# A change to a kernel

A Trainium2 kernel in raw Bass. Each change is traced through the code before it is run; then its result is given, and at the end why.

## The inputs

From the reference program:

~~~python
D_MODEL = 1024
BATCH = 1
SEQ = 512
DEPTH = 2
CHUNK = 64
Q_BLOCK = 128
HEAD_DIM = 64
HEADS_FOX = 6
HEADS_SB = 5
HEADS_DSA = 5
IDX_HEADS = 8
IDX_DIM = 64
DSA_TOPK_MAX = 256
D_FF = 4 * D_MODEL
PLE_DIM = 256
ROPE_THETA = 10000.0
LN_EPS = 1e-5
N_BRANCH = 3
NEG = -1e30
DEEPNORM_ALPHA = (2 * DEPTH) ** 0.25
DEEPNORM_BETA = (8 * DEPTH) ** -0.25
W_FOX = HEADS_FOX * HEAD_DIM
W_SB = HEADS_SB * HEAD_DIM
W_DSA = HEADS_DSA * HEAD_DIM
IN_SPLITS = (W_FOX, W_FOX, W_FOX, HEADS_FOX,
             W_SB, W_SB, W_SB,
             W_DSA, HEAD_DIM, HEAD_DIM,
             IDX_HEADS * IDX_DIM, IDX_DIM, IDX_HEADS,
             N_BRANCH * D_MODEL)
C_IN = sum(IN_SPLITS)
D_NSA = 512
D_LRU = 512
D_CONV = 512
D_MIX = D_NSA + D_LRU + D_CONV
N_HEADS = D_NSA // HEAD_DIM
N_KV = 2
N_REP = N_HEADS // N_KV
KV_W = N_KV * HEAD_DIM
L_CMP = 32
S_CMP = 16
CMP_HIDDEN = 256
L_SLC = 64
K_SEL = 16
WINDOW = 512
LRU_BLOCKS = 8
LRU_BLOCK_W = D_LRU // LRU_BLOCKS
LRU_CONV = 4
def setup_inputs(seed=0):
    out = dict(first_inputs(seed))
    for name, value in second_inputs(seed + 1).items():
        if name != "x":
            out[name + "_2"] = value
    return out
def setup_inputs(seed=0):
    import zlib
    import numpy as np
    out = dict(_drawn_inputs(seed))
    spreads = {}
    factors = {'b_forget': 2.748,
     'norm_g_2': 3.154,
     'b_gate_2': 22.011,
     'cmp_pos_2': 8.0,
     'lru_b_a_2': 25.983,
     'lru_b_i_2': 8.0,
     'conv_dw_b_2': 5.063,
     'conv_ln_g_2': 8.0,
     'conv_ln_b_2': 8.0,
     'final_g_2': 8.051,
     'lru_conv_b_2': 2.795}
    for name, (base, spread) in spreads.items():
        noise = np.random.default_rng([zlib.crc32(name.encode()), seed]).standard_normal(out[name].shape)
        drawn = base * np.exp(spread * noise) if base else spread * noise
        out[name] = __import__('jax').numpy.asarray(drawn.astype(out[name].dtype))
    for name, factor in factors.items():
        out[name] = (out[name] * factor).astype(out[name].dtype)
    return out
~~~

## The kernel

This version passes the check below. Parts that the changes do not touch are left out, as marked.

~~~python
from contextlib import ExitStack
import math
import numpy as np
import concourse.bass as bass
from concourse import mybir
F32 = mybir.dt.float32
F32R = mybir.dt.float32r
BF16 = mybir.dt.bfloat16
I32 = mybir.dt.int32
ALU = mybir.AluOpType
ACT = mybir.ActivationFunctionType
AX = mybir.AxisListType.X
# ... lines 13 to 63 left out
PB_G, PB_BG, PB_BA, PB_BI, PB_LAM, PB_LCW, PB_LCB = 0, 8, 9, 13, 17, 21, 37
# ... lines 65 to 68 left out
def plan(nc, ctx):
    S = Plan()
    S.nc = nc
# ... lines 72 to 76 left out
    S.raw = [at(f"w_raw{s}", [P, W], F32, 4 * s) for s in range(SLOTS)]
    S.wh = [at(f"w_hi{s}", [P, W], F32R, 16 + 4 * s) for s in range(SLOTS)]
    S.wl = [at(f"w_lo{s}", [P, W], F32R, 32 + 4 * s) for s in range(SLOTS)]
    S.xh = at("x_hi", [P, KT * SEQ], F32R, 48)
    S.xl = at("x_lo", [P, KT * SEQ], F32R, 64)
    S.gates = at("gates", [P, 3 * KT * SEQ], F32, 80)
    S.ml = at("merged_lo", [P, KT * SEQ], F32R, 80)
    S.plep = at("ple_proj", [P, KT * SEQ], F32, 80)
    S.qkv = at("proj", [P, A_NPROJ * SEQ], F32, 96)
    S.t = at("ln_in", [P, KT * SEQ], F32, 96)
    S.yacc = at("ffn_sum", [P, KT * SEQ], F32, 96)
    S.praw = at("p_raw", [P, 2 * SEQ], F32, 112)
    S.ph = at("p_hi", [P, 2 * SEQ], F32R, 116)
    S.pl = at("p_lo", [P, 2 * SEQ], F32R, 120)
    S.r = [at(f"idx_relu{e}", [P, SEQ], F32, 96 + 2 * e) for e in range(2)]
    S.sacc = at("idx_sum", [P, 9 * P], F32, 100)
    S.nz = [at(f"neg_abs{e}", [P, n], F32, kb) for e, n, kb in ((0, 3 * P, WK + 16.5), (1, SEQ, 128))]
    S.score = at("idx_score", [P, 9 * P], F32, 140)
    S.dmask = at("sparse_mask", [P, 9 * P], BF16, 144.5)
    S.rh = at("rhs_hi", [P, KT * SEQ], F32R, 130)
    S.rl = at("rhs_lo", [P, KT * SEQ], F32R, 146)
    S.vt = at("v_tok", [P, QB * A_NVT * P], F32, 148)
    S.otok = at("o_tok", [P, QB * D], F32, 162)
    S.mh = at("merged_hi", [P, KT * SEQ], F32R, 162)
    S.cos = at("cos", [P, SEQ], F32, 178)
    S.sin = at("sin", [P, SEQ], F32, 180)
    S.con = at("constants", [P, C_N], F32, 182)
    S.ones = at("ones", [P, P], F32, 185.75)
    S.negones = at("neg_ones", [P, P], F32, 186.25)
    S.idb = at("ident_bf", [P, P], BF16, 186.75)
    S.causb = at("causal_bf", [P, P], BF16, 187)
    S.strictb = at("strict_bf", [P, P], BF16, 187.25)
    S.chunkb = at("chunk_bf", [P, P], BF16, 187.5)
    S.wk = [at(f"work{n}", [P, SEQ], F32, WK + 2 * n) for n in range(8)]
    S.sp = at("softplus_sum", [P, 11 * P], F32, WK + 6)
    S.stk_w = at("stick_weights", [P, 10 * P], F32, WK + 11.5)
    S.c = at("log_f_sum", [P, SEQ], F32, WK + 16)
# ... lines 114 to 117 left out
    S.prmA = small("params_a", DEPTH * PA_N)
    S.cur = small("params_cur", PA_N)
    S.nm = [small(f"neg_max{e}", 1) for e in range(4)]
    S.rs = [small(f"row_sum{e}", 1) for e in range(4)]
    S.rinv = [small(f"row_inv{e}", 1) for e in range(2)]
    S.top = [small(f"top8_{b}", 8) for b in range(3)]
    S.tick = small("tick", 32)
    S.eps = small("ln_eps", 1)
    S.res = at("residual", [P, KT * SEQ], F32, 80)
    S.q = at("b_q", [P, 4 * SEQ], F32, 96)
    S.kv = {n: at(f"b_{n}", [P, SEQ], F32, 104 + 2 * i) for i, n in enumerate(("kc", "ks", "kw", "vc", "vs", "vw", "gl"))}
    S.vbd = at("cmp_values", [P, 2 * 4 * HD], F32, 104)
    S.vtok = {"s": at("b_vs_tok", [P, SEQ], F32, 174.75), "w": at("b_vw_tok", [P, SEQ], F32, 112)}
    S.gate = at("b_gate_tok", [P, QB * 3 * B_HEADS], F32, 116)
    S.cmx, S.csum = (at(f"cmp_{n}", [P, QB * B_HEADS], F32, 116.5 + d) for n, d in (("max", 0), ("sum", 0.25)))
    S.mnh, S.mnl = at("nsa_hi", [P, 4 * SEQ], F32R, 96), at("nsa_lo", [P, 4 * SEQ], F32R, 104)
    S.zl, S.zc, S.zn = (at(f"silu_z_{n}", [P, 4 * SEQ], F32, 118 + 8 * i) for i, n in enumerate(("lru", "conv", "nsa")))
    S.uc = at("glu_out", [P, 4 * UC_W], F32, 142)
    S.ls = at("lru_tanh", [P, 4 * SEQ], F32, 142)
    S.ot2 = at("b_o_tok", [P, QB * 512], F32, 142)
    S.cacc = at("conv_sum", [P, 4 * SEQ], F32, 150.5)
    S.up = at("lru_in", [P, 4 * UP_W], F32, 158.5)
    S.la = at("lru_log_a", [P, 4 * SEQ], F32, 158.5)
    S.xc = at("lru_conv", [P, 4 * SEQ], F32, 166.75)
    S.xch, S.xcl = at("lru_conv_hi", [P, 4 * SEQ], F32R, 142), at("lru_conv_lo", [P, 4 * SEQ], F32R, 158.5)
    S.hkh, S.hkl = (at(f"cmp_hid_k_{n}", [P, 2 * NB2], F32R, 176.75 + d) for n, d in (("hi", 0), ("lo", 0.5)))
    S.kcb = at("cmp_keys", [P, HD], F32, 177.75)
    S.blk = [at(f"cmp_blocks_{n}", [P, 16 * NB2], F32, WK + 4 * i) for i, n in enumerate("kv")]
    S.lri, S.lrt = at("lru_i", [P, 4 * SEQ], F32, 48), at("lru_tmp", [P, 4 * SEQ], F32, 64)
    S.lnsq = [S.kv["vc"], S.kv["vw"]]
    S.hvh, S.hvl = (at(f"cmp_hid_v_{n}", [P, SEQ], F32R, WK + 2 * i) for i, n in ((1, "hi"), (2, "lo")))
    S.pos = at("positions", [P, SEQ], I32, WK + 8)
    S.prmB = at("params_b", [P, SEQ], F32, WK + 16)
    S.cmask = small("cmp_mask", QB * 32)
    S.curB = small("params_b_cur", PB_N)
    S.lam = [small(f"lam{n}", 4) for n in range(5)]
    S.rg = [small(f"gate_inv{e}", 1) for e in range(2)]
    S.eps2, S.halfpi, S.tiny = small("rms_eps", 1), small("half_pi", 1), small("tiny", 1)
    S.ps = [nc.alloc_psum_tensor(f"bank{n}", [P, SEQ], F32) for n in range(8)]
    S.X = S.ps[4:]
# ... lines 158 to 161 left out
    S.raw_landed, S.hi_ready, S.lo_ready = ring("raw_landed"), ring("hi_ready"), ring("lo_ready")
    S.unit_done, S.bank_free = ring("unit_done"), ring("bank_free")
    S.sem = sem
    S.con_landed = sem("con_landed")
    S.x_ready = sem("x_ready")
    S.scaled = sem("scaled")
    S.rot_ready = sem("rot_ready")
    S.rope_done = sem("rope_done")
    S.vt_ready = sem("vt_ready")
    S.vt_done = sem("vt_done")
    S.logf_in = sem("logf_in")
    S.logf_out = sem("logf_out")
    S.idx_ready = sem("idx_ready")
    S.relu_done = sem("relu_done")
    S.idx_acc = sem("idx_acc")
    S.mask_ready = sem("mask_ready")
    S.fox_staged = sem("fox_staged")
    S.fox_aug = sem("fox_aug")
    S.s_staged = sem("s_staged")
    S.d_staged = sem("d_staged")
    S.stk_z = sem("stk_z")
    S.stk_na = sem("stk_na")
    S.stk_ln = sem("stk_ln")
    S.stk_sp = sem("stk_sp")
    S.stk_c = sem("stk_c")
    S.stk_a = sem("stk_a")
    S.stk_o = sem("stk_o")
    S.stk_oev = sem("stk_oev")
    S.ot_ready = sem("ot_ready")
    S.ot_hi = sem("ot_hi")
    S.ot_done = sem("ot_done")
    S.merge_x = sem("merge_x")
    S.merge_done = sem("merge_done")
    S.t_ready = sem("t_ready")
# ... lines 196 to 229 left out
    S.lru_gate = sem("lru_gate")
# ... lines 231 to 233 left out
    S.beta_ready = sem("beta_ready")
    S.lru_scanned, S.lru_done = sem("lru_scanned"), sem("lru_done")
    S.blk_raw = [sem(f"blk_raw_{n}") for n in "kv"]
# ... lines 237 to 253 left out
    S.cl_sq = sem("cl_sq")
    S.cl_var = sem("cl_var")
    S.cl_std = sem("cl_std")
# ... lines 257 to 283 left out
class Step:
    def __init__(self, b, qk, v, norm, scale=None, ready=()):
# ... lines 286 to 290 left out
        self.scale = scale
# ... lines 292 to 325 left out
def pool_program(S, pool):
# ... lines 327 to 332 left out
    with pool.Fori(0, DEPTH) as L:
# ... lines 334 to 340 left out
        pool.wait_ge(S.lru_scanned, L + 1)
        nc.gpsimd.tensor_tensor(x4h, S.lrt[:, :], S.zl[:, :], ALU.mult)
        nc.gpsimd.tensor_tensor(S.la[:, :], S.lrt[:, :], S.zl[:, :], ALU.mult)
        pool.drain()
        nc.gpsimd.tensor_tensor(x4l, S.la[:, :], x4h.bitcast(F32), ALU.subtract).then_inc(S.lru_done, 1)
# ... lines 346 to 348 left out
def turned(S, n):
    return (S.X[2], S.ps[2])[n % 2]
def out_of(S, n):
    return (S.X[3], S.ps[3])[n % 2][:, 0:HD]
# ... lines 353 to 397 left out
def attn_act(S, act, Z, n0, steps, after=None):
    nc = S.nc
    N = len(steps)
    def exps(n):
# ... lines 402 to 406 left out
        nc.scalar.activation(S.wk[4 + n % 2][:, 0:w], S.X[n % 2][:, 0:w], ACT.Exp, bias=S.nm[n % 4][:, :],
# ... lines 408 to 417 left out
def attn_dve(S, dve, Z, n0, steps, after=None):
# ... lines 419 to 424 left out
    def store(n):
        nc.vector.reciprocal(S.rinv[n % 2][:, :], S.rs[n % 4][:, :])
        dve.drain()
        if steps[n].scale:
            steps[n].scale(n)
# ... lines 430 to 487 left out
def stk_bank(S, m):
    return (S.X[0], S.X[1], S.X[3], S.ps[2])[m % QB]
# ... lines 490 to 532 left out
def stk_act(S, act, n0, heads, after=None):
# ... lines 534 to 536 left out
    def log(m):
# ... lines 538 to 541 left out
        nc.scalar.activation(t, t, ACT.Ln, bias=1.0).then_inc(S.stk_ln, 1)
# ... lines 543 to 595 left out
def ln_mean_pe(S, pe, n0, t_sem, t0, t, i, unit):
    def mean(j):
        pe.wait_ge(t_sem, t0 + j + 1)
        return S.nc.tensor.matmul(S.X[0][:, :], S.ones[:, :], seq(t, j), start=(j == 0), stop=(j == KT - 1))
# ... lines 600 to 605 left out
def ln_pe(S, pe, n0):
    for j in range(KT):
        pe.wait_ge(S.ln_sq, n0 * KT + j + 1)
        S.nc.tensor.matmul(S.X[1][:, :], S.ones[:, :], S.wk[j % 2][:, :], start=(j == 0),
                           stop=(j == KT - 1)).then_inc(S.ln_var, 1)
def ln_act(S, act, n0, t, g, b, between=None):
# ... lines 612 to 618 left out
    nc.scalar.activation(S.wk[2][:, :], S.X[1][:, :], ACT.Sqrt, bias=S.eps[:, :]).then_inc(S.ln_std, 1)
    for j in range(KT):
        act.wait_ge(S.ln_y, n0 * KT + j + 1)
        for o in (seq(S.xh, j), S.wk[4 + j % 4][:, :]):
            m = nc.scalar.activation(o, seq(t, j), ACT.Identity, scale=S.cur[:, g + j:g + j + 1], bias=S.cur[:, b + j:b + j + 1])
# ... lines 624 to 648 left out
def gate_fill(S, pe, L, i, first, tiles):
    for x in tiles:
# ... lines 651 to 656 left out
        pe_tile(S, s, k, S.ps[u % 2][:, :], S.xh, S.xl, k, k == 0, k == KT - 1)
# ... lines 658 to 660 left out
def a_tensor(S, pe):
    nc = S.nc
    ident = S.con[:, C_ID:C_ID + P]
    with pe.Fori(0, DEPTH) as L:
        G = lambda u, i=0: L * A_GROUPS + u // SLOTS + i
        with pe.Fori(0, 6) as i:
            for u in range(SLOTS):
                pe_unit(S, pe, u, G(u, i), S.ps[u][:, :], S.xh, S.xl,
                        None if u else S.x_ready, L * 2 * KT).then_inc(S.unit_done[u], 1)
        for u in (24, 25):
            pe_unit(S, pe, u, G(u), S.ps[u % SLOTS][:, :], S.xh, S.xl).then_inc(S.unit_done[u % SLOTS], 1)
# ... lines 672 to 723 left out
        with pe.Fori(0, 2) as i:
            pe.wait_ge(S.ot_done, (L + 1) * KT)
            for jj in range(4):
# ... lines 727 to 732 left out
                for k in range(3):
                    pe_tile(S, s, k, S.ps[s][:, :], S.rh, S.rl, k, k == 0, k == 2)
# ... lines 735 to 741 left out
        for i in range(2):
            ln_mean_pe(S, pe, L * 2, S.t_ready, L * KT, S.t, i,
                       lambda j: pe_unit(S, pe, A_OUT + j, G(A_OUT + j, i), S.ps[(A_OUT + j) % SLOTS][:, :], S.mh, S.ml,
# ... lines 745 to 750 left out
        for u in (A_PLE, A_PLE + 1):
# ... lines 752 to 757 left out
            for o in range(4):
                for k in range(2):
                    pe_tile(S, s, 2 * o + k, S.ps[o][:, :], S.ph, S.pl, k, k == 0, k == 1)
            S.last.then_inc(S.unit_done[s], 1)
        with pe.Fori(0, 4) as q:
            with pe.Fori(0, 2) as i:
                pe.wait_ge(S.bank_free[(A_PLE + 1) % SLOTS], G(A_PLE + 1) + 2)
                for u in range(A_FFN, A_FFN + SLOTS):
                    pe_unit(S, pe, u, G(u, q * 4 + i), S.ps[u % SLOTS][:, :], S.xh, S.xl,
                            None if u > A_FFN else S.x_ready, L * 2 * KT + KT).then_inc(S.unit_done[u % SLOTS], 1)
            with pe.Fori(0, 2) as i:
                for u in range(A_FFN, A_FFN + SLOTS):
                    pe_unit(S, pe, u, G(u, q * 4 + i + 2), S.ps[u % SLOTS][:, :], S.rh, S.rl,
                            None if u > A_FFN else S.ffn_h, (L * 4 + q) * KT + 2).then_inc(S.unit_done[u % SLOTS], 1)
        for i in range(2):
            ln_mean_pe(S, pe, L * 2 + 1, S.y_ready, L * KT + 2, S.yacc, i,
                       lambda j: pe_unit(S, pe, A_PG + j, G(A_PG + j, i), S.ps[(A_PG + j) % SLOTS][:, :], S.xh,
                                         S.xl).then_inc(S.unit_done[(A_PG + j) % SLOTS], 1))
        ln_pe(S, pe, L * 2 + 1)
def a_scalar(S, act, p_dram):
    nc = S.nc
    def take(u, g, out, func, banks=SLOTS):
        s = u % SLOTS
        act.wait_ge(S.unit_done[s], g + 1)
        nc.scalar.activation(out, S.ps[u % banks][:, :], func).then_inc(S.bank_free[s], 1)
# ... lines 783 to 786 left out
    with act.Fori(0, DEPTH) as L:
# ... lines 788 to 803 left out
        nc.scalar.activation(lf, lf, ACT.Ln, bias=1.0).then_inc(S.logf_out, 1)
# ... lines 805 to 852 left out
        with act.Fori(0, 2) as i:
            for jj in range(4):
                for d in range(3):
                    t = cols(S.gates, i * SLOTS + d * KT + jj)
                    m = nc.scalar.activation(t, t, ACT.Tanh, scale=0.5)
# ... lines 858 to 867 left out
        def ple_take(d):
# ... lines 869 to 871 left out
            for o in range(4):
                m = nc.scalar.activation(cols(S.plep, 4 * d + o), S.ps[o][:, :], ACT.Copy)
# ... lines 874 to 877 left out
        with act.Fori(0, 4) as q:
            with act.Fori(0, 2) as i:
                for j in range(SLOTS):
# ... lines 881 to 884 left out
                    nc.scalar.activation(S.wk[j % 2][:, :], S.ps[s][:, :], ACT.Relu).then_inc(S.bank_free[s], 1)
# ... lines 886 to 893 left out
        with act.Fori(0, 2) as i:
            for j in range(SLOTS):
# ... lines 896 to 899 left out
                nc.scalar.activation(S.wk[4 + j % 2][:, :], S.ps[s][:, :], ACT.Tanh, scale=0.5).then_inc(S.bank_free[s], 1)
# ... lines 901 to 912 left out
def a_vector(S, dve):
    nc = S.nc
    with dve.Fori(0, DEPTH) as L:
# ... lines 916 to 987 left out
        with dve.Fori(0, 2) as i:
            for jj in range(4):
# ... lines 990 to 994 left out
                nc.vector.scalar_tensor_tensor(out=a, in0=cols(S.gates, i * 4 + jj), scalar=1.0, in1=S.ps[s][:, :],
# ... lines 996 to 1014 left out
        with dve.Fori(0, 2) as i:
            for j in range(SLOTS):
# ... lines 1017 to 1020 left out
                nc.vector.scalar_tensor_tensor(out=t, in0=cols(S.xh, i * SLOTS + j).bitcast(F32), scalar=ALPHA,
                                               in1=S.ps[s][:, :], op0=ALU.mult, op1=ALU.add).then_inc(S.bank_free[s], 1)
# ... lines 1023 to 1031 left out
        with dve.Fori(0, 4) as q:
# ... lines 1033 to 1040 left out
            with dve.Fori(0, 2) as i:
                for j in range(SLOTS):
# ... lines 1043 to 1046 left out
                    nc.vector.tensor_tensor(y, y, S.ps[s][:, :], ALU.add).then_inc(S.bank_free[s], 1)
# ... lines 1048 to 1061 left out
def seq(t, j):
    return t[:, j * SEQ:(j + 1) * SEQ]
def rms_pe(S, pe, n0, j):
    pe.wait_ge(S.rms_sq, n0 * KT + j + 1)
    S.nc.tensor.matmul(S.X[1][:, :], S.ones[:, :], S.wk[j % 4][:, :], start=(j == 0),
# ... lines 1067 to 1072 left out
def rms_root(S, act, n0):
    act.wait_ge(S.rms_var, n0 * KT + KT)
    S.nc.scalar.activation(S.wk[2][:, :], S.X[1][:, :], ACT.Sqrt, bias=S.eps2[:, :]).then_inc(S.rms_std, 1)
# ... lines 1076 to 1095 left out
def partner(S, u):
    s = u % SLOTS
    return S.ps[s - 2] if u < B_OUTL else S.X[(0, 2, 3, 0)[s]]
def pairs_pe(S, pe, L, u, rh, rl, k0, ready=None, n0=0):
# ... lines 1100 to 1104 left out
    for o, bank in ((0, S.ps[s]), (1, partner(S, u))):
# ... lines 1106 to 1110 left out
def nsa_steps(S, L, i):
    steps = []
    for tt in range(2):
        staged = ((S.q_staged, L * 10 + i * 4 + 2 * tt + 2),)
        for src, k, br in (("s", S.kv["ks"], 1), ("w", S.kv["kw"], 2)):
            for e in range(2):
                for b in range(QB):
# ... lines 1118 to 1121 left out
                        return S.vtok[src][:, kt * P + e * HD:kt * P + (e + 1) * HD]
                    def scale(n, b=b, e=e, br=br, tt=tt):
                        gate = cols2(S.gate, b * 3 * B_HEADS + e * 12 + tt * 3 + br, i, 6, 1)
                        S.nc.vector.tensor_scalar(S.rg[n % 2][:, :], S.rinv[n % 2][:, :], gate, None, ALU.mult)
                    def norm(n, b=b, e=e, tt=tt):
                        o = cols2(S.ot2, b * 512 + e * 256 + tt * HD, i, 2 * HD, HD)
                        S.nc.vector.scalar_tensor_tensor(out=o, in0=out_of(S, n), scalar=S.rg[n % 2][:, :], in1=o,
                                                         op0=ALU.mult, op1=ALU.add).then_inc(S.nsa.out, 1)
                    steps.append(Step(b, qk, v, norm, scale, () if b or e or br == 2 else staged))
    return steps
def out_fill(S, pe, L, i, n):
    j, k = divmod(n, KT)
    o, kk = divmod(k, 4)
    g = GB(L, B_OUTL, i)
    if k == 0:
        pe.wait_ge(S.lo_ready[j], g + 1)
        pe.wait_ge(S.first_added, L * 8 + i * 4 + j + 1)
    if k == 4:
        pe.wait_ge(S.bank_free[(j - 1) % SLOTS], g + 2 if j else g + 1)
    pe_tile(S, j, k, S.ps[o][:, :], S.xh, S.xl, i * 4 + kk, kk == 0, kk == 3)
    if k == 3:
        S.last.then_inc(S.first_out, 1)
    if k == KT - 1:
        S.last.then_inc(S.unit_done[j], 1)
def out_add(S, dve, L, i, j, o):
    if o == 0:
        dve.wait_ge(S.first_out, L * 8 + i * 4 + j + 1)
    else:
        dve.wait_ge(S.unit_done[j], GB(L, B_OUTL, i) + 1)
    r = seq(S.res, 2 * j + o)
    S.nc.vector.tensor_tensor(r, r, S.ps[o][:, :], ALU.add).then_inc(S.bank_free[j] if o else S.first_added, 1)
def rope_tiles(S):
    return [S.kv[n][:, :] for n in ("kc", "ks", "kw")] + [seq(S.q, t) for t in range(4)]
NROPE = 7
ROPE_AT = 8
def b_tensor(S, pe):
    nc = S.nc
    ident = S.con[:, C_ID:C_ID + P]
    for j in range(KT):
        rms_pe(S, pe, 0, j)
    with pe.Fori(0, DEPTH) as L:
        with pe.Fori(0, 5) as i:
            for u in range(SLOTS):
                pe_unit(S, pe, u, GB(L, u, i), S.ps[u][:, :], S.xh, S.xl, None if u else S.x_ready,
                        KT * (1 + 2 * DEPTH) + L * KT).then_inc(S.unit_done[u], 1)
        for u in range(20, B_ZL):
            pe_unit(S, pe, u, GB(L, u), S.ps[u % SLOTS][:, :], S.xh, S.xl).then_inc(S.unit_done[u % SLOTS], 1)
        for x in range(12):
            if x == 0:
                pe.wait_ge(S.bank_free[B_G % SLOTS], GB(L, B_G) + 2)
            if x == 2:
                pe.wait_ge(S.bvt_done, L * 2 + 1)
            if x < 3:
                for t in range(QB):
                    m = nc.tensor.transpose(S.X[2 + x % 2][:, t * P:(t + 1) * P],
                                            S.kv[("vs", "vw", "gl")[x]][:, t * P:(t + 1) * P], ident)
                m.then_inc(S.bvt_ready, 1)
            if x == ROPE_AT:
                pe.wait_ge(S.bank_free[(B_Q + 3) % SLOTS], GB(L, B_Q + 3) + 2)
            for n in range(max(0, 2 * (x - ROPE_AT)), max(0, min(NROPE, 2 * (x - ROPE_AT) + 2))):
                if n >= 2:
                    pe.wait_ge(S.b_rope_done, L * NROPE + n - 1)
                nc.tensor.matmul(S.X[n % 2][:, :], S.con[:, C_ROT:C_ROT + P], rope_tiles(S)[n], start=True,
                                 stop=True).then_inc(S.b_rot_ready, 1)
            if x == 11:
                pe.wait_ge(S.dw_done, L + 1)
                pe.wait_ge(S.gl_done, L + 1)
                for t in range(4):
                    mm = nc.tensor.matmul(S.X[2][:, :], S.ones[:, :], seq(S.cacc, t), start=(t == 0), stop=(t == 3))
                mm.then_inc(S.cl_mean, 1)
            u = B_ZL + x
            pe_unit(S, pe, u, GB(L, u), S.ps[u % SLOTS][:, :], S.xh, S.xl).then_inc(S.unit_done[u % SLOTS], 1)
        s = B_BD % SLOTS
        for u in range(B_BD - SLOTS, B_BD):
            pe.wait_ge(S.bank_free[u % SLOTS], GB(L, u) + 2)
        pe.wait_ge(S.lo_ready[s], GB(L, B_BD) + 1)
        pe.wait_ge(S.xc_split, L + 1)
        for t in range(4):
            if t >= 2:
                pe.wait_ge(S.lru_gate, L * 4 + t - 1)
# ... lines 1202 to 1217 stand in the diff
                    c = (4 + 2 * kv) * SEQ + lp * NB2
                    wh, wl = (t[s][:, k * 256:(k + 1) * 256] for t in (S.wh, S.wl))
                    bh, bl = (t[:, c:c + NB2] for t in (S.xh, S.xl))
                    out = S.X[kv][0:NB2, 0:256]
                    nc.tensor.matmul(out, bh, wh, start=(lp == 0), stop=False)
                    nc.tensor.matmul(out, bl, wh, start=False, stop=False)
                    mm = nc.tensor.matmul(out, bh, wl, start=False, stop=(lp == 15))
                mm.then_inc(S.unit_done[s], 1)
        pe.wait_ge(S.bvt_done, L * 2 + 2)
        pe.wait_ge(S.cl_d, L * 4 + 4)
        for kv in range(2):
            pe.wait_ge(S.hid_act, L * 2 + kv + 1)
            for m in range(2):
                mm = nc.tensor.matmul(S.X[2 + kv][:, m * HD:m * HD + NB2],
                                      S.wk[0][0:NB2, kv * 256 + m * P:kv * 256 + (m + 1) * P], ident[0:NB2, 0:NB2],
                                      start=True, stop=True, skip_group_check=True)
            mm.then_inc(S.hid_turned, 1)
        s = B_CMP2 % SLOTS
        pe.wait_ge(S.lo_ready[s], GB(L, B_CMP2) + 1)
        pe.wait_ge(S.bvt_done, L * 2 + 2)
        pe.wait_ge(S.gl_done, L + 1)
        pe.wait_ge(S.hid_split, L * 2 + 1)
        for m in range(2):
            wh, wl = (t[s][:, m * P:(m + 1) * P] for t in (S.wh, S.wl))
            bh, bl = (t[:, m * NB2:(m + 1) * NB2] for t in (S.hkh, S.hkl))
            for i, (a, b) in enumerate(((wh, bh), (wh, bl), (wl, bh))):
                mm = nc.tensor.matmul(S.X[2][:, P:P + NB2], a, b, start=(m == 0 and i == 0), stop=(m == 1 and i == 2),
                                      skip_group_check=True)
        mm.then_inc(S.unit_done[s], 1)
        s = (B_CMP2 + 1) % SLOTS
        pe.wait_ge(S.lo_ready[s], GB(L, B_CMP2 + 1) + 1)
        pe.wait_ge(S.hid_split, L * 2 + 2)
        for g in range(2):
            for m in range(2):
                wh, wl = (t[s][:, m * P:m * P + HD] for t in (S.wh, S.wl))
                bh, bl = (t[:, (2 * m + g) * P:(2 * m + g + 1) * P] for t in (S.hvh, S.hvl))
                for i, (a, b) in enumerate(((bh, wh), (bh, wl), (bl, wh))):
                    mm = nc.tensor.matmul(S.X[3][:, P + g * HD:P + (g + 1) * HD], a, b, start=(m == 0 and i == 0),
                                          stop=(m == 1 and i == 2), skip_group_check=True)
        mm.then_inc(S.unit_done[s], 1)
        pe.wait_ge(S.kcb_ready, L + 1)
        for b in range(QB):
            for t in range(B_REP):
                o = S.X[b // 2][:, (b % 2) * 256:(b % 2 + 1) * 256].rearrange("p (g t n) -> p g t n", g=2, t=B_REP)[:, :, t, :]
                mm = nc.tensor.matmul(o, S.q[:, t * SEQ + b * P:t * SEQ + (b + 1) * P],
                                      S.kcb[:, :].rearrange("p (g n) -> p g n", g=2), start=True, stop=True, skip_group_check=True)
            if b % 2:
                mm.then_inc(S.cs_ready, 1)
        for u in (B_PW2, B_PW2 + 1):
            pairs_pe(S, pe, L, u, S.xh, S.xl, 4, S.un_ready, L * 4)
        pe.wait_ge(S.vbd_ready, L + 1)
        for h in range(2):
            pe.wait_ge(S.cp_ready, L * 2 + h + 1)
            for k in range(4):
                mm = nc.tensor.transpose(S.X[2 + h][:, k * P:(k + 1) * P], S.wk[4 + h][:, k * P:(k + 1) * P], ident)
            mm.then_inc(S.cpt_ready, 1)
        for b in range(QB):
            pe.wait_ge(S.cpt_copied, L * 2 + b // 2 + 1)
            if b >= 2:
                pe.wait_ge(S.oc_done, L * 4 + b - 1)
            for g in range(2):
                c = ((b % 2) * 2 + g) * P
                mm = nc.tensor.matmul(S.X[b % 2][:, g * 256:(g + 1) * 256], S.wk[6 + b // 2][:, c:c + P],
                                      S.vbd[:, g * 256:(g + 1) * 256], start=True, stop=True, skip_group_check=True)
            mm.then_inc(S.oc_ready, 1)
        with pe.Fori(0, 2) as i:
            pe.wait_ge(S.lru_done, L + 1)
            pe.wait_ge(S.oc_done, L * 4 + 4)
            pe.wait_ge(S.mc_ready, L * 4 + 4)
            pe.wait_ge(S.q_zero, L + 1)
            attn_pe(S, pe, S.nsa, L * 64 + i * 32, nsa_steps(S, L, i), ident,
                    lambda n, half: half and out_fill(S, pe, L, i, n))
        pe.wait_ge(S.nsa.out, (L + 1) * 64 + 2)
        for k in range(4):
            for b in range(QB):
                mm = nc.tensor.transpose(S.X[k][:, b * P:(b + 1) * P], S.ot2[:, b * 512 + k * P:b * 512 + (k + 1) * P], ident)
            mm.then_inc(S.bt_ready, 1)
        for j in range(4):
            pairs_pe(S, pe, L, B_OUTN + j, S.mnh, S.mnl, 0, None if j else S.mn_ready, L * 4)
            for x in range(2 * j - 2, 2 * j):
                if x >= 0:
                    rms_pe(S, pe, L + 1, x)
        rms_pe(S, pe, L + 1, KT - 2)
        rms_pe(S, pe, L + 1, KT - 1)
def b_scalar(S, act, T):
    nc = S.nc
    def take(L, u, i, out, func, **kw):
        s = u % SLOTS
        act.wait_ge(S.unit_done[s], GB(L, u, i) + 1)
        nc.scalar.activation(out, S.ps[s][:, :], func, **kw).then_inc(S.bank_free[s], 1)
        act_split(S, act, u, GB(L, u, i))
    def used(L, u, i=0):
        act.wait_ge(S.unit_done[u % SLOTS], GB(L, u, i) + 1)
        act_split(S, act, u, GB(L, u, i))
    act.dma_start(S.prmB[:, :], T["prm_b"]).then_inc(S.pb_landed, 16)
    for j in range(KT):
        rms_square(S, act, 0, j)
    with act.Fori(0, DEPTH) as L:
        rms_act(S, act, L)
        act.wait_ge(S.x_ready, KT * (2 + 2 * DEPTH) + L * KT)
        act.dma_start(S.pos[:, :], T["pos"].to_broadcast([P, SEQ])).then_inc(S.pb_landed, 16)
        act.wait_ge(S.lam_in, L + 1)
        nc.scalar.activation(S.lam[0][:, :], S.lam[0][:, :], ACT.Exp).then_inc(S.lam_out, 1)
        for j in range(SLOTS):
            c = j * UC_W + CONV_K - 1
            take(L, B_GA + j, 0, S.uc[:, c:c + SEQ], ACT.Copy, scale=0.5)
        act.wait_ge(S.ang_ready, L + 1)
        nc.scalar.activation(S.sin[:, :], S.wk[0][:, :], ACT.Sin)
        nc.scalar.activation(S.cos[:, :], S.wk[1][:, :], ACT.Sin, scale=-1.0, bias=S.halfpi[:, :]).then_inc(S.tab_ready, 1)
        for j in range(SLOTS):
            if j >= 2:
                act.wait_ge(S.glu_done, L * 4 + j - 1)
            take(L, B_GB + j, 0, S.wk[6 + j % 2][:, :], ACT.Tanh, scale=0.5)
        for j in range(SLOTS):
            c = j * UP_W + LRU_K - 1
            take(L, B_U + j, 0, S.up[:, c:c + SEQ], ACT.Copy)
        for j, name in enumerate(("kc", "ks", "kw", "vc", "vs", "vw")):
            take(L, B_KV + j, 0, S.kv[name][:, :], ACT.Copy)
        take(L, B_G, 0, S.kv["gl"][:, :], ACT.Tanh, scale=0.5, bias=S.curB[:, PB_BG:PB_BG + 1])
        for j in range(SLOTS):
            take(L, B_Q + j, 0, seq(S.q, j), ACT.Copy, scale=HD ** -0.5)
        def cut_blocks(kv, name):
            for g in range(2):
                for l2 in range(2):
                    src = S.kv[name][64 * g:64 * g + 64, :]
                    o = S.blk[kv][64 * l2:64 * l2 + 64, :].rearrange("p (a g n) -> p a g n", a=16, g=2)[:, :, g, :]
                    for half in range(2):
                        i = src[:, 16 * half:16 * half + 16 * NBLK].rearrange("p (n a l) -> p a n l", a=8, l=2)[:, :, :, l2]
                        m = nc.scalar.activation(o[:, 8 * half:8 * half + 8, :], i, ACT.Copy)
            m.then_inc(S.blk_raw[kv], 1)
        for x in range(12):
            z = (S.zl, S.zc, S.zn)[x // 4]
            take(L, B_ZL + x, 0, seq(z, x % 4), ACT.Silu)
            if x < 2:
                act.wait_ge(S.bvt_ready, L * 3 + x + 1)
                nc.scalar.activation(S.vtok["sw"[x]][:, :], S.X[2 + x][:, :], ACT.Copy).then_inc(S.bvt_done, 1)
            if x == 5:
                cut_blocks(1, "vc")
            if x == 10:
                act.wait_ge(S.dw_done, L + 1)
                nc.scalar.activation(S.xch[:, :], S.xc[:, :], ACT.Copy).then_inc(S.xc_hi, 1)
            if x == ROPE_AT + 1:
                act.wait_ge(S.b_rope_done, L * NROPE + 1)
                cut_blocks(0, "kc")
        for t in range(4):
            if t < 3:
                act.wait_ge(S.lru_ready, L * 3 + t + 1)
            else:
                act.wait_ge(S.unit_done[B_BD % SLOTS], GB(L, B_BD) + 1)
            nc.scalar.activation(seq(S.la, t), S.ps[2 * (t % 2)][:, :], ACT.Tanh, scale=0.5, bias=S.curB[:, PB_BA + t:PB_BA + t + 1])
            nc.scalar.activation(seq(S.lri, t), S.ps[2 * (t % 2) + 1][:, :], ACT.Tanh, scale=0.5,
                                 bias=S.curB[:, PB_BI + t:PB_BI + t + 1]).then_inc(S.lru_gate, 1)
        used(L, B_BD)
        for t in range(4):
            act.wait_ge(S.cl_d, L * 4 + t + 1)
            if t >= 2:
                act.wait_ge(S.cl_var, L * 4 + t - 1)
            nc.scalar.activation(S.lnsq[t % 2][:, :], seq(S.cacc, t), ACT.Square).then_inc(S.cl_sq, 1)
        act.wait_ge(S.nla_ready, L + 1)
        nc.scalar.activation(S.ls[:, :], S.la[:, :], ACT.Tanh)
        act.drain()
        nc.scalar.activation(S.la[:, :], S.la[:, :], ACT.Exp, scale=-1.0).then_inc(S.a_ready, 1)
# ... lines 1380 to 1391 stand in the diff
            used(L, B_CMP1 + u)
        hidden(1)
        used(L, B_CMP1 + 7)
        for t in range(4):
            act.wait_ge(S.cl_y, L * 4 + t + 1)
            nc.scalar.activation(seq(S.cacc, t), seq(S.cacc, t), ACT.Silu)
            act.drain()
            nc.scalar.activation(seq(S.xh, 4 + t), seq(S.cacc, t), ACT.Copy).then_inc(S.cl_hi, 1)
        used(L, B_CMP2)
        used(L, B_CMP2 + 1)
        for h in range(2):
            act.wait_ge(S.cexp_in, L * 2 + h + 1)
            nc.scalar.activation(S.wk[4 + h][:, :], S.wk[4 + h][:, :], ACT.Exp).then_inc(S.cexp_out, 1)
        for h in range(2):
            act.wait_ge(S.cpt_ready, L * 2 + h + 1)
            nc.scalar.activation(S.wk[6 + h][:, :], S.X[2 + h][:, :], ACT.Copy).then_inc(S.cpt_copied, 1)
        def nsa_stage(tt, i):
            for e in range(2):
                r = slice(64 * e, 64 * e + 64)
                q = S.q[r, tt * SEQ:(tt + 1) * SEQ] if isinstance(i, int) else S.q[r, bass.ds(i * 2 * SEQ + tt * SEQ, SEQ)]
                nc.scalar.activation(S.wk[2 * tt + e][r, :], q, ACT.Copy).then_inc(S.q_staged, 1)
        def nsa_after(n, i):
            if n == 2:
                nsa_stage(1, i)
            if n == 20:
                nsa_stage(0, 1 - i)
            if n and n % KT == 0:
                used(L, B_OUTL + n // KT - 1, i)
        nsa_stage(0, 0)
        used(L, B_PW2)
        used(L, B_PW2 + 1)
        for t in range(4):
            act.wait_ge(S.mc_y, L * 4 + t + 1)
            nc.scalar.activation(seq(S.xh, 4 + t), seq(S.zc, t), ACT.Copy).then_inc(S.mc_hi, 1)
        with act.Fori(0, 2) as i:
            attn_act(S, act, S.nsa, L * 64 + i * 32, nsa_steps(S, L, i),
                     lambda n: nsa_after(n, i))
            used(L, B_OUTL + 3, i)
        for k in range(4):
            act.wait_ge(S.mn_y, L * 4 + k + 1)
            nc.scalar.activation(seq(S.mnh, k), seq(S.zn, k), ACT.Copy).then_inc(S.mn_hi, 1)
        for j in range(4):
            used(L, B_OUTN + j)
            for x in (2 * j, 2 * j + 1):
                rms_square(S, act, L + 1, x)
    rms_root(S, act, DEPTH)
def free_bank(S, dve, u):
    s = u % SLOTS
    S.nc.vector.memset(S.tick[:, 24 + s:25 + s], 0.0).then_inc(S.bank_free[s], 1)
def b_rope_tables(S, dve, L):
    nc = S.nc
    ang, k, r = S.wk[2][:, :], S.wk[3][:, :], S.wk[0][:, :]
    two_pi = (6.25, 0.033203125, 2 * math.pi - 6.25 - 0.033203125)
    magic = 1.5 * 2.0 ** 23
    dve.wait_ge(S.pb_landed, 16 * (L + 2))
    nc.vector.tensor_copy(ang, S.pos[:, :])
    dve.drain()
    nc.vector.tensor_scalar(ang, ang, S.prmB[:, PB_INV:PB_INV + 1], None, ALU.mult)
    dve.drain()
    nc.vector.tensor_scalar(k, ang, 1 / (2 * math.pi), magic, ALU.mult, ALU.add)
    dve.drain()
    nc.vector.tensor_scalar(k, k, magic, None, ALU.subtract)
    dve.drain()
    nc.vector.scalar_tensor_tensor(out=r, in0=k, scalar=-two_pi[0], in1=ang, op0=ALU.mult, op1=ALU.add)
    for part in two_pi[1:]:
        dve.drain()
        nc.vector.scalar_tensor_tensor(out=r, in0=k, scalar=-part, in1=r, op0=ALU.mult, op1=ALU.add)
    dve.drain()
    nc.vector.tensor_scalar(r, r, 3.1415925, -3.1415925, ALU.min, ALU.max)
    dve.drain()
    nc.vector.scalar_tensor_tensor(out=S.wk[1][:, :], in0=r, scalar=-1.0, in1=r, op0=ALU.mult, op1=ALU.max).then_inc(S.ang_ready, 1)
def b_softplus(S, dve, L):
    nc = S.nc
    e, y, y2, p, m = (t[:, :] for t in S.lam)
    lam = S.curB[:, PB_LAM:PB_LAM + 4]
    dve.wait_ge(S.lam_out, L + 1)
    nc.vector.tensor_scalar(y, e, 2.0, None, ALU.add)
    dve.drain()
    nc.vector.reciprocal(y, y)
    dve.drain()
# ... lines 1472 to 1485 left out
def b_vector(S, dve):
    nc = S.nc
    col = lambda c: S.curB[:, c:c + 1]
    stt = nc.vector.scalar_tensor_tensor
# ... lines 1490 to 1494 left out
    with dve.Fori(0, DEPTH) as L:
# ... lines 1496 to 1503 left out
        stt(out=S.lam[0][:, :], in0=lam, scalar=-1.0, in1=lam, op0=ALU.mult, op1=ALU.min).then_inc(S.lam_in, 1)
# ... lines 1505 to 1507 left out
        for j in range(4):
# ... lines 1509 to 1511 left out
            stt(out=t, in0=S.wk[6 + j % 2][:, :], scalar=1.0, in1=t, op0=ALU.add, op1=ALU.mult).then_inc(S.glu_done, 1)
        for k in range(LRU_K):
            for t in range(4):
                src, o, w = S.up[:, t * UP_W + k:t * UP_W + k + SEQ], seq(S.xc, t), col(PB_LCW + t * LRU_K + k)
                if k == 0:
                    dve.wait_ge(S.bank_free[t], GB(L, B_U + t) + 2)
                    nc.vector.tensor_scalar(o, src, w, col(PB_LCB + t), ALU.mult, ALU.add)
                else:
                    stt(out=o, in0=src, scalar=w, in1=o, op0=ALU.mult, op1=ALU.add)
            dve.drain()
        for t in range(4):
            nc.vector.tensor_scalar(seq(S.cacc, t), S.uc[:, t * UC_W:t * UC_W + SEQ], col(PB_DW + t * CONV_K), col(PB_DWB + t),
                                    ALU.mult, ALU.add)
        dve.drain()
        with dve.Fori(0, (CONV_K - 1) // 3) as i:
            for k in range(1, 4):
                for t in range(4):
                    stt(out=seq(S.cacc, t), in0=S.uc[:, bass.ds(i * 3 + (k + t * UC_W), SEQ)],
                        scalar=S.curB[:, bass.ds(i * 3 + (k + PB_DW + t * CONV_K), 1)], in1=seq(S.cacc, t), op0=ALU.mult, op1=ALU.add)
                dve.drain()
        dve.wait_ge(S.bvt_ready, L * 3 + 3)
        nc.vector.tensor_scalar(S.gate[:, :].rearrange("p (b c) -> p b c", b=QB),
                                S.X[2][:, :].rearrange("p (b c) -> p b c", b=QB)[:, :, 0:3 * B_HEADS], 1.0, 0.5,
                                ALU.add, ALU.mult).then_inc(S.gl_done, 1)
        nc.vector.memset(S.tick[:, 28:29], 0.0).then_inc(S.dw_done, 1)
        dve.wait_ge(S.tab_ready, L + 1)
        for n, t in enumerate(rope_tiles(S)):
            a, b = S.wk[4 + n % 2][:, :], S.wk[6 + n % 2][:, :]
            nc.vector.tensor_tensor(a, t, S.cos[:, :], ALU.mult)
            dve.wait_ge(S.b_rot_ready, L * NROPE + n + 1)
            nc.vector.tensor_tensor(b, S.X[n % 2][:, :], S.sin[:, :], ALU.mult)
            dve.drain()
            nc.vector.tensor_tensor(t, a, b, ALU.add).then_inc(S.b_rope_done, 1)
        dve.wait_ge(S.cl_mean, L + 1)
        for t in range(4):
            stt(out=seq(S.cacc, t), in0=S.X[2][:, :], scalar=-2.0, in1=seq(S.cacc, t), op0=ALU.mult, op1=ALU.add).then_inc(S.cl_d, 1)
        dve.wait_ge(S.unit_done[(B_BD - 1) % SLOTS], GB(L, B_BD - 1) + 1)
        for kv in range(2):
            dve.wait_ge(S.blk_raw[kv], L + 1)
            t = S.blk[kv][:, :].rearrange("p (a n) -> p a n", a=16)
            pos = S.curB[:, PB_POS + 16 * kv:PB_POS + 16 * kv + 16]
            c = (4 + 2 * kv) * SEQ
            bh, bl = S.xh[:, c:c + 16 * NB2], S.xl[:, c:c + 16 * NB2]
            nc.vector.tensor_tensor(t, t, pos.unsqueeze(2).to_broadcast([P, 16, NB2]), ALU.add)
            dve.drain()
            nc.vector.tensor_copy(bh, S.blk[kv][:, :])
            dve.drain()
            nc.vector.tensor_tensor(bl, S.blk[kv][:, :], bh.bitcast(F32), ALU.subtract).then_inc(S.blk_ready, 1)
        dve.wait_ge(S.lru_gate, L * 4 + 4)
        free_bank(S, dve, B_BD)
        for t in range(4):
            m = nc.vector.tensor_scalar(seq(S.la, t), seq(S.la, t), 1.0, col(PB_LAM + t), ALU.add, ALU.mult)
        m.then_inc(S.nla_ready, 1)
        stt(out=S.lri[:, :], in0=S.lri[:, :], scalar=1.0, in1=S.xc[:, :], op0=ALU.add, op1=ALU.mult)
        nc.vector.memset(S.kcb[:, :], 0.0)
        nc.vector.memset(S.vbd[:, :], 0.0)
        dve.drain()
        def split_hidden(kv):
            dve.wait_ge(S.hid_turned, L * 2 + kv + 1)
            for u in range(4):
                free_bank(S, dve, B_CMP1 + 4 * kv + u)
            h = S.X[2 + kv][:, 0:2 * HD].rearrange("p (m n) -> p m n", m=2)[:, :, 0:NB2]
            if kv == 0:
                hh, hl = (t[:, :].rearrange("p (m n) -> p m n", m=2) for t in (S.hkh, S.hkl))
                nc.vector.tensor_copy(hh, h)
                dve.drain()
                nc.vector.tensor_tensor(hl, h, hh.bitcast(F32), ALU.subtract).then_inc(S.hid_split, 1)
            else:
                nc.vector.memset(S.hvh[:, :].bitcast(F32), 0.0)
                nc.vector.memset(S.hvl[:, :].bitcast(F32), 0.0)
                dve.drain()
                rep = lambda x, i: x[:, i * P:(i + 1) * P].rearrange("p (j n) -> p j n", j=4)[:, :, 0:NBLK]
                one = lambda i: h[:, i // 2, (i % 2) * NBLK:(i % 2 + 1) * NBLK].unsqueeze(1).to_broadcast([P, 4, NBLK])
                for i in range(4):
                    nc.vector.tensor_copy(rep(S.hvh, i), one(i))
                dve.drain()
                for i in range(4):
                    m = nc.vector.tensor_tensor(rep(S.hvl, i), one(i), rep(S.hvh, i).bitcast(F32), ALU.subtract)
                m.then_inc(S.hid_split, 1)
        dve.wait_ge(S.a_ready, L + 1)
# ... lines 1592 to 1603 stand in the diff
        for t in range(4):
            nc.vector.tensor_tensor(seq(S.cacc, t), seq(S.cacc, t), S.wk[3][:, :], ALU.mult)
        dve.drain()
        for t in range(4):
            nc.vector.tensor_scalar(seq(S.cacc, t), seq(S.cacc, t), col(PB_LNG + t), col(PB_LNB + t),
# ... lines 1609 to 1619 stand in the diff
                m = nc.vector.tensor_copy(S.vbd[32 * t:32 * t + 32, (4 * g + t) * HD:(4 * g + t + 1) * HD],
                                          S.X[3][32 * t:32 * t + 32, P + g * HD:P + (g + 1) * HD])
        m.then_inc(S.vbd_ready, 1)
        free_bank(S, dve, B_CMP2)
        free_bank(S, dve, B_CMP2 + 1)
        for h in range(2):
            dve.wait_ge(S.cs_ready, L * 2 + h + 1)
            p4 = S.wk[4 + h][:, :].rearrange("p (b t n) -> p b t n", b=2, t=B_HEADS)
            p3 = S.wk[4 + h][:, :].rearrange("p (r n) -> p r n", n=32)
            mask = S.cmask[:, 64 * h:64 * h + 64].rearrange("p (b n) -> p b n", b=2).unsqueeze(2).to_broadcast([P, 2, B_HEADS, 32])
            mx = S.cmx[:, 16 * h:16 * h + 16]
            nc.vector.tensor_tensor(p4, S.X[h][:, :].rearrange("p (b t n) -> p b t n", b=2, t=B_HEADS), mask, ALU.add)
            dve.drain()
            nc.vector.tensor_reduce(mx, p3, AX, ALU.max)
            dve.drain()
            nc.vector.tensor_scalar(mx, mx, NEG / 10, None, ALU.max)
            dve.drain()
            nc.vector.tensor_tensor(p3, p3, mx.unsqueeze(2).to_broadcast([P, 16, 32]), ALU.subtract).then_inc(S.cexp_in, 1)
        for t in range(4):
            dve.wait_ge(S.cl_hi, L * 4 + t + 1)
            nc.vector.tensor_tensor(seq(S.xl, 4 + t), seq(S.cacc, t), seq(S.xh, 4 + t).bitcast(F32), ALU.subtract).then_inc(S.un_ready, 1)
        for h in range(2):
            dve.wait_ge(S.cexp_out, L * 2 + h + 1)
            p3 = S.wk[4 + h][:, :].rearrange("p (r n) -> p r n", n=32)
            sm = S.csum[:, 16 * h:16 * h + 16]
            nc.vector.tensor_reduce(sm, p3, AX, ALU.add)
            dve.drain()
            nc.vector.tensor_scalar(sm, sm, 1e-30, None, ALU.max)
            dve.drain()
            nc.vector.reciprocal(sm, sm)
            dve.drain()
            gate = S.gate[:, 48 * h:48 * h + 48].rearrange("p (r c) -> p r c", c=3)[:, :, 0]
            nc.vector.tensor_tensor(sm, sm, gate, ALU.mult)
            dve.drain()
            nc.vector.tensor_tensor(p3, p3, sm.unsqueeze(2).to_broadcast([P, 16, 32]), ALU.mult).then_inc(S.cp_ready, 1)
        for n in range(4):
            e = 1 - n % 2
            m = nc.vector.memset(S.wk[n][64 * e:64 * e + 64, :], 0.0)
        m.then_inc(S.q_zero, 1)
        for b in range(QB):
            dve.wait_ge(S.oc_ready, L * 4 + b + 1)
            nc.vector.tensor_copy(S.ot2[:, b * 512:(b + 1) * 512], S.X[b % 2][:, :]).then_inc(S.oc_done, 1)
        for d in range(2):
            u = B_PW2 + d
            s = u % SLOTS
            dve.wait_ge(S.unit_done[s], GB(L, u) + 1)
            nc.vector.tensor_tensor(seq(S.zc, 2 * d), seq(S.zc, 2 * d), S.ps[s][:, :], ALU.mult).then_inc(S.mc_y, 1)
            nc.vector.tensor_tensor(seq(S.zc, 2 * d + 1), seq(S.zc, 2 * d + 1), partner(S, u)[:, :], ALU.mult).then_inc(S.mc_y, 1)
            dve.drain()
            free_bank(S, dve, u)
        for t in range(4):
            dve.wait_ge(S.mc_hi, L * 4 + t + 1)
            nc.vector.tensor_tensor(seq(S.xl, 4 + t), seq(S.zc, t), seq(S.xh, 4 + t).bitcast(F32), ALU.subtract).then_inc(S.mc_ready, 1)
        with dve.Fori(0, 2) as i:
            attn_dve(S, dve, S.nsa, L * 64 + i * 32, nsa_steps(S, L, i),
                     lambda n: n and n % 4 == 0 and out_add(S, dve, L, i, *divmod(n // 4 - 1, 2)))
            out_add(S, dve, L, i, 3, 1)
            dve.drain()
        for k in range(4):
            dve.wait_ge(S.bt_ready, L * 4 + k + 1)
            nc.vector.tensor_tensor(seq(S.zn, k), seq(S.zn, k), S.X[k][:, :], ALU.mult).then_inc(S.mn_y, 1)
        for k in range(4):
            dve.wait_ge(S.mn_hi, L * 4 + k + 1)
            nc.vector.tensor_tensor(seq(S.mnl, k), seq(S.zn, k), seq(S.mnh, k).bitcast(F32), ALU.subtract).then_inc(S.mn_ready, 1)
        for j in range(4):
            s = (B_OUTN + j) % SLOTS
            dve.wait_ge(S.unit_done[s], GB(L, B_OUTN + j) + 1)
            nc.vector.tensor_tensor(seq(S.res, 2 * j), seq(S.res, 2 * j), S.ps[s][:, :], ALU.add).then_inc(S.res_ready, 1)
            nc.vector.tensor_tensor(seq(S.res, 2 * j + 1), seq(S.res, 2 * j + 1), partner(S, B_OUTN + j)[:, :],
                                    ALU.add).then_inc(S.res_ready, 1)
            free_bank(S, dve, B_OUTN + j)
    dve.wait_ge(S.rms_std, DEPTH + 1)
    nc.vector.reciprocal(S.wk[3][:, :], S.wk[2][:, :])
    dve.drain()
    for j in range(KT):
        stt(out=seq(S.res, j), in0=seq(S.res, j), scalar=S.prmB[:, PB_FINAL + j:PB_FINAL + j + 1], in1=S.wk[3][:, :],
            op0=ALU.mult, op1=ALU.mult).then_inc(S.y_done, 1)
def prime(S, dve, sems):
    for n, sm in enumerate([sm for sm, times in sems for _ in range(times)]):
        S.nc.vector.memset(S.tick[:, n:n + 1], 0.0).then_inc(sm, 1)
# ... lines 1700 to 1702 left out
def setup_vector(S, dve):
# ... lines 1704 to 1706 left out
    nc.vector.memset(S.ones[:, :], 1.0 / D)
    nc.vector.memset(S.negones[:, :], -1.0)
    nc.vector.memset(S.eps[:, :], LN_EPS)
    nc.vector.memset(S.eps2[:, :], RMS_EPS)
# ... lines 1711 to 1774 left out
def units_b(a, l):
# ... lines 1776 to 1788 left out
    c1 = [w1[kv, q * 4 * P:(q + 1) * 4 * P].reshape(4, P, 256).transpose(1, 0, 2).reshape(P, KT * P) for kv in range(2) for q in range(4)]
# ... lines 1790 to 1872 left out
~~~

## The check

Each version is built for the chip and then run in the instruction-level simulator with its race detector on. The run must end, and the outputs must be finite and agree with the reference within bounds. A version can fail by a data race, a semaphore race, a deadlock, NaN or inf, wrong values, a read of memory that it has not written, or a refusal by the build. The simulator fills memory that was never written with NaN and refuses most reads of bytes that still belong to an earlier tile. The race detector takes semaphore waits and drains, with what follows from them, as order. Queue order serves between TensorE's matmuls and transposes, except in the row-tile case below; on another engine it does not order a compute instruction's write after an earlier compute instruction's read, whatever the distance. It also counts as data races, when nothing orders them, two engines on one PSUM bank and 32-partition quadrant, reads included; two matmuls from different row tiles of one tiling mode into one bank and quadrant; and two Pool instructions in which different Q7 cores both read or both write the same 16 partitions, the cores being counted from each operand's start partition. A wait on an engine's compute instruction covers its earlier compute instructions. Most reads of SBUF or PSUM bytes last written under another tensor's name are refused, padding included.

## Change 1, to the kernel above

~~~diff
--- before.py
+++ after.py
@@ -1202,16 +1202,17 @@
             for d in range(2):
                 pe_tile(S, s, 2 * t + d, S.ps[2 * (t % 2) + d][:, :], S.xch, S.xcl, t, True, True)
             S.last.then_inc(S.lru_ready if t < 3 else S.unit_done[s], 1)
-        pe.wait_ge(S.lru_gate, L * 4 + 4)
-        for t in range(4):
-            pe.wait_ge(S.cl_sq, L * 4 + t + 1)
-            nc.tensor.matmul(S.ps[1][:, :], S.ones[:, :], S.lnsq[t % 2][:, :], start=(t == 0), stop=(t == 3)).then_inc(S.cl_var, 1)
         pe.wait_ge(S.b_rope_done, (L + 1) * NROPE)
         for kv in range(2):
             pe.wait_ge(S.blk_ready, L * 2 + kv + 1)
             for q in range(4):
                 u = B_CMP1 + 4 * kv + q
                 s = u % SLOTS
+                if kv == 0 and q == 2:
+                    pe.wait_ge(S.lru_gate, L * 4 + 4)
+                    for t in range(4):
+                        pe.wait_ge(S.cl_sq, L * 4 + t + 1)
+                        nc.tensor.matmul(S.ps[1][:, :], S.ones[:, :], S.lnsq[t % 2][:, :], start=(t == 0), stop=(t == 3)).then_inc(S.cl_var, 1)
                 pe.wait_ge(S.lo_ready[s], GB(L, u) + 1)
                 for k in range(4):
                     lp = 4 * q + k
@@ -1380,12 +1381,12 @@
         def hidden(kv):
             act.wait_ge(S.unit_done[(B_CMP1 + 3) % SLOTS], GB(L, B_CMP1 + 4 * kv + 3) + 1)
             nc.scalar.activation(S.wk[0][0:NB2, kv * 256:(kv + 1) * 256], S.X[kv][0:NB2, 0:256], ACT.Silu).then_inc(S.hid_act, 1)
+        act.wait_ge(S.cl_var, L * 4 + 4)
+        nc.scalar.activation(S.wk[3][:, :], S.ps[1][:, :], ACT.Sqrt, scale=2.0, bias=S.eps2[:, :]).then_inc(S.cl_std, 1)
         used(L, B_CMP1)
         used(L, B_CMP1 + 1)
         act.wait_ge(S.b2_ready, L + 1)
         nc.scalar.activation(S.ls[:, :], S.ls[:, :], ACT.Sqrt, bias=S.tiny[:, :]).then_inc(S.beta_ready, 1)
-        act.wait_ge(S.cl_var, L * 4 + 4)
-        nc.scalar.activation(S.wk[3][:, :], S.ps[1][:, :], ACT.Sqrt, scale=2.0, bias=S.eps2[:, :]).then_inc(S.cl_std, 1)
         used(L, B_CMP1 + 2)
         hidden(0)
         for u in range(3, 7):
@@ -1592,12 +1593,6 @@
         nc.vector.tensor_tensor(S.lrt[:, :], S.la[:, :], S.la[:, :], ALU.mult)
         dve.drain()
         stt(out=S.ls[:, :], in0=S.lrt[:, :], scalar=1.0, in1=S.ls[:, :], op0=ALU.add, op1=ALU.mult).then_inc(S.b2_ready, 1)
-        dve.wait_ge(S.beta_ready, L + 1)
-        stt(out=S.lri[:, :], in0=S.lri[:, :], scalar=0.5, in1=S.ls[:, :], op0=ALU.mult, op1=ALU.mult)
-        dve.drain()
-        for t in range(4):
-            m = nc.vector.tensor_tensor_scan(seq(S.lrt, t), seq(S.la, t), seq(S.lri, t), 0.0, ALU.mult, ALU.add)
-        m.then_inc(S.lru_scanned, 1)
         dve.wait_ge(S.cl_std, L + 1)
         nc.vector.reciprocal(S.wk[3][:, :], S.wk[3][:, :])
         dve.drain()
@@ -1609,11 +1604,17 @@
                                     ALU.mult, ALU.add).then_inc(S.cl_y, 1)
         split_hidden(0)
         split_hidden(1)
+        dve.wait_ge(S.beta_ready, L + 1)
+        stt(out=S.lri[:, :], in0=S.lri[:, :], scalar=0.5, in1=S.ls[:, :], op0=ALU.mult, op1=ALU.mult)
         dve.wait_ge(S.unit_done[B_CMP2 % SLOTS], GB(L, B_CMP2) + 1)
         for g in range(2):
             m = nc.vector.tensor_copy(S.kcb[64 * g:64 * g + 64, 32 * g:32 * g + NBLK],
                                       S.X[2][64 * g:64 * g + 64, P + g * NBLK:P + (g + 1) * NBLK])
         m.then_inc(S.kcb_ready, 1)
+        dve.drain()
+        for t in range(4):
+            m = nc.vector.tensor_tensor_scan(seq(S.lrt, t), seq(S.la, t), seq(S.lri, t), 0.0, ALU.mult, ALU.add)
+        m.then_inc(S.lru_scanned, 1)
         dve.wait_ge(S.unit_done[(B_CMP2 + 1) % SLOTS], GB(L, B_CMP2 + 1) + 1)
         for g in range(2):
             for t in range(4):
~~~

### Trace

1. The hunks, in order.
 - PE: the four `cl_var` matmuls (`ps[1]`, `lnsq`) and their `lru_gate` wait move from before CMP1 into CMP1 at kv=0, q=2.
 - ACT: the `cl_std` Sqrt (`ps[1]` to `wk[3]`) moves ahead of `used(B_CMP1)`, `used(B_CMP1 + 1)` and the `b2_ready` wait.
 - DVE: the `beta_ready` wait, the `lri` product, a drain and the four scans leave their place before `cl_std`.
 - DVE: the wait and product return after `split_hidden(1)`. The drain and scans with `lru_scanned` return after the `kcb` copies.

2. Can PE reach q=2 while ACT is blocked? At L=0, Square t=2 waits `cl_var` ≥ 1 and t=3 waits ≥ 2. PE first needs `b_rope_done` 7, `blk_ready` 1 and `lo_ready` for CMP1 units 0 and 1. DVE raises `blk_ready` after `cl_d`, `unit_done` of `B_BD-1` and `blk_raw`, all passed before ACT reaches the Squares. Each slot is refilled by `act_split` of the unit four earlier. Units 0 and 1 therefore depend on the ZL takes, not on `used(B_CMP1)`. PE proceeds: cl_sq 1, cl_var 1, cl_sq 2, cl_var 2, then t=2 and t=3 on ACT. No cycle here.

3. PSUM during the interleave: CMP1 accumulates in `X[0]`, which is `ps[4]`; the variance group is in `ps[1]`. The Trainium skill's PSUM page limits the start flag's clearing to the bank written, so the open `X[0]` group keeps its bits. `ps[1]` was last read by ACT for t=2 of the BD gates, and the `lru_gate` wait of 4 moved with the matmuls. The first CMP1 matmuls now precede that wait, but `X[0]` was last read by rope, covered by `b_rope_done`.

4. Is `wk[3]` free when ACT writes it earlier? `blk[1]` starts at WK+4 KiB and runs through most of WK+6..8, where `wk[3]` lies. DVE reads `blk[1]` for the second `blk_ready`. PE's `cl_var` only follows the first `blk_ready` at kv=0, and the `b2_ready` wait that once stood before the Sqrt now follows it. However, ACT already passed `act.wait_ge(S.nla_ready, L + 1)`, incremented on DVE after both `blk` rounds. A wait covers earlier instructions of that engine, so the write is ordered.

5. Does the earlier Sqrt starve anything? Its wait for `cl_var` 4 needs only CMP1 units 0 and 1 on PE. After it, `used` releases slots for units 4 and 5. `b2_ready` needs `a_ready`, which was raised earlier. This closes.

6. DVE data: `lri` and `ls` must survive until the moved product. `ls` at 142..150 KiB meets `ot2`, written later on DVE. `lri` at 48..56 meets `x4h`, which Pool writes only after `lru_scanned`. CMP1 operands start at tile 4 of `xh`, 56 KiB, outside `lri`. The hidden splits write near 176.75 and `wk[1]`, `wk[2]`. Nothing overwrites them.

7. Were drains lost? The product writes `lri`, the `kcb` copies touch other bytes, then `dve.drain()` precedes `tensor_tensor_scan(seq(S.lrt, t), ...)`. That drain also orders the scan's write of `lrt` after the b2 product's read. Removing the old block leaves `wait_ge(S.cl_std)` before reciprocal of `wk[3]`. `cacc` was read by Squares, ordered through cl_sq, cl_var and cl_std.

8. Can DVE wait in a circle? `split_hidden` needs `hid_turned`, hence `hid_act`, hence ACT past `beta_ready`; ACT never waits for the scan there. PE's `B_CMP2` needs `hid_split` 1 and `lo_ready`. All precede the product's consumers.

9. Pool waits `lru_scanned`, which now follows `unit_done` of `B_CMP2`. If Pool makes the lo halves, those of CMP1 units 4..7 and CMP2 must come before that wait. The deciding lines (334 to 340, 346 to 348) are left out. The printed consumer, `wait_ge(S.lru_done, L + 1)`, stands only before OUTL, after PW2, so a late position fits; no printed line makes a cycle.

10. Downstream: `vbd` copies wait `unit_done` of `B_CMP2+1` as before, only later. Pool's `zl`, `la` and `lrt` reads follow `lru_scanned`, and attention waits `lru_done`. Arithmetic is unchanged.

11. The riskiest new access is ACT's early write of `wk[3]` over `blk[1]`, closed by the `nla_ready` wait. The remaining risk is a deadlock through Pool's unprinted position. The forecast is that the version passes.

Verdict before the run: it passes the check (chance of passing: 77 in 100).

### Result

The version passed the check.

## Why change 1 passed

A near version failed with a data race:

~~~text
RaceCondition: Single-core race (core 0)
READ(lru_i_155) without proper synchronization with prior op WRITE(lru_i_155) which is DVE instruction #1637, but this READ is only synchronized with DVE instructions through #1632.
Prior Instruction I-8659 : DVE TensorScalarPtr wait:S[beta_ready]>=R[DVE_tmp_8202] out=[dt.float32@lru_i_155_set:[[2048, 128], [1, 2048]]] in=[dt.float32@lru_i_155_set:[[2048, 128], [1, 2048]], 0.5, dt.float32@lru_tanh_142_set:[[2048, 128], [1, 2048]]] op0=AluOpType.mult reverse0=False op1=AluOpType.mult reverse1=False apply_transpose=False is_tensor_scalar_addr=False is_scalar_tensor_tensor=True is_tensor_tensor_scan=False negate_second_output=False 
[cut]
~~~

From that version to this one:

~~~diff
--- before.py
+++ after.py
@@ -1612,4 +1612,5 @@
                                       S.X[2][64 * g:64 * g + 64, P + g * NBLK:P + (g + 1) * NBLK])
         m.then_inc(S.kcb_ready, 1)
+        dve.drain()
         for t in range(4):
             m = nc.vector.tensor_tensor_scan(seq(S.lrt, t), seq(S.la, t), seq(S.lri, t), 0.0, ALU.mult, ALU.add)
~~~

The product moved below `split_hidden(1)` writes all of `S.lri`, and `tensor_tensor_scan(seq(S.lrt, t), seq(S.la, t), seq(S.lri, t), ...)` then reads it on the same engine. The old block held a `dve.drain()` between the two. The new place holds the `unit_done` wait, the two `kcb` copies and, just before the scans, an added `dve.drain()`.

The near version differs by that one line. Its message names the prior write: the TensorScalarPtr waiting on `beta_ready`, DVE instruction #1637, writing `lru_i_155`. The read was synchronized only through #1632. The cut message does not print the reader; it is likely the first scan. The count fits: four `rep(S.hvl, i)` subtracts follow the last drain in `split_hidden(1)`, and the product follows them.

The `unit_done` wait does not help, because nothing printed makes that PE work depend on the product. The rule comes from the check as stated, which takes waits and drains as order, and from the message. The Trainium skill's VectorE page likewise says that queue order alone does not make a same-engine read-after-write safe, though it measured one intervening op as enough. The near version on a chip is not run.

The early Sqrt into `S.wk[3]`, over `S.blk[1]`, is held by `act.wait_ge(S.nla_ready, L + 1)`.

The trace in hindsight. The forecast was right. Step 7 decided it: it found the added drain between the product and the scans, the exact line the near version lacks. Step 11 nevertheless ranked the `wk[3]` write as riskiest; step 4 had closed that soundly.

Step 2 is false in "all passed before ACT reaches the Squares": `act.wait_ge(S.cl_d, L * 4 + t + 1)` stands inside the Squares loop. There is still no cycle, since DVE's `cl_d` does not wait on the Squares.

Steps 2 and 5 rest on the unprinted `act_split` for the slot refills. Step 6 rests on an unprinted `x4h` address. Step 9 left Pool's position open; the pass settles in the simulator that no deadlock arises there.

To carry over. When a producer and its same-engine consumer on VectorE are moved with other instructions placed between them, check that a drain or a wait covering the producer still stands before the consumer; the instructions between do not count as order for this checker.
